# A change to a kernel

A Trainium2 kernel in raw Bass. Each change is traced through the code before it is run; then its result is given, and at the end why.

## The inputs

From the reference program:

~~~python
D_MODEL = 1024
BATCH = 1
SEQ = 256
DEPTH = 1
MEM_LEN = 256
ROPE_THETA = 500000.0
EPS = 1e-6
NEG = -1e30
Q_BLOCK = 128
N_BRANCH = 3
BRANCH_WIDTH = 512
A_HEADS = 8
A_HEAD_DIM = 64
A_ROT = A_HEAD_DIM // 4
IDX_HEADS = 8
IDX_DIM = 64
IDX_ROT = IDX_DIM // 4
TOPK_MAX = 256
B_HEADS = 8
B_NOPE = 64
B_ROPE = 32
B_VDIM = 64
B_QK = B_NOPE + B_ROPE
B_Q_RANK = 384
B_KV_RANK = 256
M_HEADS = 4
M_HEAD_DIM = 128
SPLITS = (
    A_HEADS * A_HEAD_DIM,
    A_HEADS * A_HEAD_DIM,
    A_HEADS * A_HEAD_DIM,
    IDX_HEADS * IDX_DIM,
    IDX_DIM,
    IDX_HEADS,
    BRANCH_WIDTH,
    B_Q_RANK,
    B_KV_RANK,
    B_ROPE,
    BRANCH_WIDTH,
    M_HEADS * M_HEAD_DIM,
    BRANCH_WIDTH,
    N_BRANCH * D_MODEL,
)
D_IN = (4 * A_HEADS * A_HEAD_DIM + IDX_DIM + IDX_HEADS + BRANCH_WIDTH
        + B_Q_RANK + B_KV_RANK + B_ROPE + BRANCH_WIDTH
        + M_HEADS * M_HEAD_DIM + BRANCH_WIDTH + N_BRANCH * D_MODEL)
CHUNK = 64
DA_HEADS = 4
DA_QK_DIM = D_MODEL // 16
def setup_inputs(seed=0):
    out = dict(first_inputs(seed))
    for name, value in second_inputs(seed + 1).items():
        if name != "x":
            out[name + "_2"] = value
    return out
def setup_inputs(seed=0):
    import zlib
    import numpy as np
    out = dict(_drawn_inputs(seed))
    spreads = {}
    factors = {'g_qn_a': 4.446,
     'g_kn_a': 7.616,
     'g_cq': 5.809,
     'g_ckv': 5.054,
     'g_qn_b': 5.232,
     'g_kn_b': 5.168,
     'g_mem': 8.0,
     'g_qn_m': 6.777,
     'g_kn_m': 7.871,
     'da_out_norm_2': 2.77,
     'norm_cross_2': 8.0,
     'norm_mem_2': 4.029,
     'cross_q_norm_2': 8.0,
     'cross_k_norm_2': 5.317,
     'b_group_2': 28.64,
     'b_expert_2': 29.377,
     'gla_out_norm_2': 4.15,
     'norm_ffn_2': 8.0}
    for name, (base, spread) in spreads.items():
        noise = np.random.default_rng([zlib.crc32(name.encode()), seed]).standard_normal(out[name].shape)
        drawn = base * np.exp(spread * noise) if base else spread * noise
        out[name] = __import__('jax').numpy.asarray(drawn.astype(out[name].dtype))
    for name, factor in factors.items():
        out[name] = (out[name] * factor).astype(out[name].dtype)
    return out
~~~

## The kernel

This version passes the check below. Parts that the changes do not touch are left out, as marked.

~~~python
import math
from contextlib import ExitStack
import numpy as np
import concourse.bass as bass
from concourse import mybir
F32 = mybir.dt.float32
I32 = mybir.dt.int32
BF16 = mybir.dt.bfloat16
U32 = mybir.dt.uint32
ALU = mybir.AluOpType
ACT = mybir.ActivationFunctionType
AX_X = mybir.AxisListType.X
P = 128
D = 1024
S = 256
TT = S // P
KD = D // P
# ... lines 18 to 23 left out
N_EXPERTS = 32
N_GROUPS = 4
PER_GROUP = N_EXPERTS // N_GROUPS
D_EXPERT = 512
GROUP = 4
CAP = 128 // GROUP
GROUPS = N_EXPERTS // GROUP
# ... lines 31 to 33 left out
RING = 4
STREAM = 10
IN_QA, IN_KI, IN_ZA, IN_CQ, IN_CKV, IN_ZB, IN_QM, IN_ZM, IN_GATES = 0, 2048, 2120, 2632, 3016, 3304, 3816, 4328, 4840
PJ_QA, PJ_KA, PJ_VA, PJ_QI, PJ_KI, PJ_WI, PJ_CKV, PJ_KR, PJ_CQ, PJ_QM, PJ_W = 0, 512, 1024, 1536, 2048, 2112, 2120, 2376, 2408, 2792, 3304
GC_NORM, GC_MEM, GC_MIX, GC_CROSS, GC_MEM2, GC_CQ, GC_CKV, GC_GATEB, GC_N = 0, 8, 16, 24, 32, 40, 43, 45, 47
GB_A, GB_B, GB_M, GB_DA, GB_DAO, GB_GLAO, GB_X, GB_ROUTE, GB_LAM, GB_N = 0, 128, 320, 576, 704, 832, 960, 1472, 1508, 1764
def two_block_layer(nc, A, out):
    ctx = ExitStack()
    with ctx:
        def sb(name, cols, dt=F32, parts=P):
            return ctx.enter_context(nc.sbuf_tensor(name, [parts, cols], dt))
        def sem(name):
            return ctx.enter_context(nc.semaphore(name))
        ring = sb("ring", RING * SLOT)
        PJ = sb("PJ", 2 * SLOT)
        BIG1 = sb("BIG1", 3072 + 1024 + TT * D)
        ZT = BIG1[:, 0:3072]
        PT = BIG1[:, 3072:4096]
        X = BIG1[:, 4096:6144]
        BIG2 = sb("BIG2", TT * D + 768 + TT * S + KD * S)
        R3 = BIG2[:, 0:2048]
        IX = BIG2[:, 2048:2816]
        SEL = BIG2[:, 2816:3328]
        XT = BIG2[:, 3328:5376]
        R1 = sb("R1", TT * D)
        R2 = sb("R2", KD * S)
        R4 = sb("R4", 1536)
        R5 = sb("R5", 4096)
        SQE = sb("SQE", SLOT)
        ident = sb("ident", P)
        causal = sb("causal", S)
        past = sb("past", P)
# ... lines 66 to 72 stand in the diff
        GC = sb("GC", GC_N)
        GF = sb("GF", KD)
        GB = sb("GB", GB_N)
        pos_i = sb("pos_i", TT, I32)
        trig = PJ[:, 7936:8128]
        iota_i = trig[:, 0:64].bitcast(I32)
        GW = PJ[0:16, 7680:7936]
        GRT = R4[0:16, 0:S]
        WR = R4[:, 0:KD * 36]
        RT = R4[:, 512:1056]
        SQ = SQE[:, 0:2048]
        SME = SQE[:, 2048:4096]
        SM, EX = SME[:, 0:1024], SME[:, 1024:2048]
        GR = EX[0:GC_N, 512:640]
        ROT = PT[:, 0:512]
        MS = sb("MS", 32)
        NW = sb("NW", 4 * 32)
        NWI = sb("NWI", 32, I32)
        RS = sb("RS", 32)
        SMALL = sb("SMALL", 80)
        FLAG = sb("FLAG", 1, I32)
        slots = [ring[:, i * SLOT:(i + 1) * SLOT] for i in range(RING)] + [PJ[:, 0:SLOT], PJ[:, SLOT:2 * SLOT]]
        def v2(t, n=D):
            return t[:, 0:TT * n].rearrange("p (t n) -> p t n", t=TT)
        def kt(ap, k):
            return ap.rearrange("p (k s) -> p k s", k=k)
        X3, R1v, R3v = v2(X), v2(R1), v2(R3)
        ZTv = v2(ZT)
        XT3, R2T = kt(XT[:, :], KD), kt(R2[:, :], KD)
        PJ3 = PJ[:, 0:TT * PJ_W].rearrange("p (t n) -> p t n", t=TT)
        QB = R4[:, :].rearrange("p (t n) -> p t n", t=TT)
        KB = R2[:, 0:1536].rearrange("p (t h d) -> p t h d", t=TT, h=8)
        KNB = R3[:, 0:1024].rearrange("p (t h d) -> p t h d", t=TT, h=8)
        VB = R3[:, 1024:2048].rearrange("p (t h d) -> p t h d", t=TT, h=8)
        CQT, CKVT = kt(R2[:, 0:768], 3), kt(R2[:, 768:1280], 2)
        YT = kt(ZT[:, :], 12)
        QPAD = kt(R5[:, 0:2048], 8)
        KT4 = kt(R5[:, 2048:3072], 4)
        KIT = R5[:, 2048:2304]
        QBT, KBT = kt(R5[:, 0:2048], 8), kt(R5[:, 2048:4096], 8)
        QMT, KMT = kt(R5[:, 0:1024], 4), kt(R5[:, 1024:2048], 4)
# ... lines 114 to 116 left out
        KNZ, KPZ, QLZ = (kt(ZT[:, i * 1024:(i + 1) * 1024], 4) for i in range(3))
        QP, QN, KE = (kt(PJ[:, 5120 + i * 512:5632 + i * 512], 2) for i in range(3))
# ... lines 119 to 121 left out
        LZ, LA, LG_, LSUM = (T[:, i * 512:(i + 1) * 512] for T in (SM, EX) for i in range(2))
# ... lines 123 to 126 left out
        CQ8, CK8 = kt(R5[:, 0:2048], 8), kt(R5[:, 2048:4096], 8)
# ... lines 128 to 146 left out
        M_xt = kt(R1[:, 0:1024], KD)
        M_o, M_gated, M_hid = R2[:, 0:1024], R2[:, 1024:1536], R2[:, 1536:2048]
        M_hidt, M_place = kt(R3[:, 0:512], 4), R3[:, 512:768]
        M_pick, M_gpick = (R3[:, 768 + i * 256:1024 + i * 256].rearrange("p (t n) -> p t n", t=TT) for i in range(2))
        spare = [R5[:, :], SQE[:, :], BIG2[:, 1280:5376], BIG1[:, 2048:6144]]
        OUT = v2(R1)
        ACC = [ctx.enter_context(nc.psum_tensor(f"ACC{i}", [P, 1024], F32)) for i in range(2)]
        AUX = [ctx.enter_context(nc.psum_tensor(f"AUX{i}", [P, 512], F32)) for i in range(4)]
# ... lines 155 to 180 left out
        masked = sem("masked")
        exped = sem("exped")
        normed = sem("normed")
        tanh_ready = sem("tanh_ready")
        merged_ready = sem("merged_ready")
        lambda_dots = sem("lambda_dots")
        lambda_exp = sem("lambda_exp")
        decay_a = sem("decay_a")
        decay_e = sem("decay_e")
        gla_products = sem("gla_products")
        gla_padded = sem("gla_padded")
        mix_ready = sem("mix_ready")
        route_work = sem("route_work")
        route_exp = sem("route_exp")
        route_ready = sem("route_ready")
        rank_ready = sem("rank_ready")
        flag_ready = sem("flag_ready")
        dve_steps = sem("dve_steps")
        act_steps = sem("act_steps")
        pool_steps = sem("pool_steps")
        x_in_sum = sem("x_in_sum")
        moe_landed = [sem(f"moe_landed{i}") for i in range(STREAM)]
        moe_picks = sem("moe_picks")
        moe_gathered = sem("moe_gathered")
        moe_input = sem("moe_input")
# ... lines 206 to 217 stand in the diff
        all_input = sem("all_input")
        all_gate = sem("all_gate")
        all_tanh = sem("all_tanh")
        all_gated = sem("all_gated")
        all_hidden = sem("all_hidden")
# ... lines 223 to 231 stand in the diff
        def cols(w, a, b, k=KD):
            return w.rearrange("(k p) n -> p k n", p=P)[:, 0:k, a:b]
        W1, W2 = A["w_in"][0], A["w_in_2"][0]
        chunks = [
            ("mk", 512, [(0, cols(A["w_mem_kv"][0], 0, 512))]),
            ("mv", 512, [(0, cols(A["w_mem_kv"][0], 512, 1024))]),
            ("cq", 384, [(0, cols(W1, IN_CQ, IN_CQ + 384))]),
            ("small", 360, [(0, cols(W1, IN_KI, IN_KI + 72)), (72, cols(W1, IN_CKV, IN_CKV + 288))]),
            ("qi", 512, [(0, cols(W1, 1536, 2048))]),
            ("uq", 768, [(0, cols(A["w_uq"][0], 0, 768, 3))]),
            ("ukv", 1024, [(0, cols(A["w_ukv"][0], 0, 1024, 2))]),
            ("qa", 512, [(0, cols(W1, 0, 512))]),
            ("ka", 512, [(0, cols(W1, 512, 1024))]),
            ("va", 512, [(0, cols(W1, 1024, 1536))]),
            ("za", 512, [(0, cols(W1, IN_ZA, IN_ZA + 512))]),
            ("zb", 512, [(0, cols(W1, IN_ZB, IN_ZB + 512))]),
            ("qm", 512, [(0, cols(W1, IN_QM, IN_QM + 512))]),
            ("zm", 512, [(0, cols(W1, IN_ZM, IN_ZM + 512))]),
        ]
        for n in range(3):
            for h in range(2):
                chunks.append((f"gate{n}{h}", 512, [(0, cols(W1, IN_GATES + n * D + h * 512, IN_GATES + n * D + h * 512 + 512))]))
            chunks.append((f"wb{n}", 1024, [(0, cols(A["w_branch"][0, n], 0, 1024, 4))]))
        for h in range(2):
# ... lines 256 to 287 left out
        def wait_full(eng, key):
            if key in acc_no:
                n = acc_no[key]
                eng.wait_ge(acc_full[n % 2], n // 2 + 1)
                return ACC[n % 2]
            b, n = aux_no[key]
            eng.wait_ge(aux_full[b], n + 1)
            return AUX[b]
# ... lines 296 to 360 left out
        WG, WU, WD = (A[n][0] for n in ("w_e_gate_2", "w_e_up_2", "w_e_down_2"))
        stream = [slots[4], slots[5]] + [slots[chunk_at[name] % RING] for name in ("wcq0", "wcq1")] + spare[0:2] + [
            slots[chunk_at[name] % RING] for name in ("wco0", "wco1")] + spare[2:4]
        def load_no(g, kind, e):
            return (g * 3 + kind) * GROUP + e
        all_gates, all_down = [kt(stream[i], KD) for i in range(2)], kt(stream[2], 4)
        block = ctx.enter_context(nc.Block())
        @block.tensor
        def _(pe):
            def acc(key):
# ... lines 371 to 374 left out
                return ACC[n % 2], acc_full[n % 2]
            def aux(b, key):
# ... lines 377 to 381 left out
                return AUX[b], aux_full[b]
# ... lines 383 to 441 left out
            def attend(name, a=0, b=None):
                score, value, dims = branches[name]
                U = len(units[name])
                for s in range(a, U + 3 if b is None else b):
# ... lines 446 to 466 left out
                    if s >= 3:
# ... lines 468 to 473 left out
                        for d in range(dims):
                            for j in range(nk // P):
                                first, last = j == 0, j == nk // P - 1
                                if name == "DA":
                                    mm = nc.tensor.matmul(bank[:, 0:P], p[:, j * P:(j + 1) * P], value(j, h, d),
                                                          start=first, stop=last)
                                elif name in ("A", "B"):
                                    for i in range(2):
                                        mm = nc.tensor.matmul(bank[64 * i:64 * i + 64, i * P:(i + 1) * P],
                                                              value(j, h, d)[:, 64 * i:64 * i + 64],
                                                              p[:, j * 256 + i * P:j * 256 + (i + 1) * P],
                                                              start=first, stop=last)
                                else:
                                    mm = nc.tensor.matmul(bank[:, d * 256:(d + 1) * 256], value(j, h, d),
                                                          p[:, j * 256:(j + 1) * 256], start=first, stop=last)
# ... lines 489 to 662 left out
            for t in range(TT):
                bank, full = aux(3, ("gla", t))
                for h in range(4):
                    o = bank[:, h * P:(h + 1) * P]
                    nc.tensor.matmul(o, ATT[:, t, h, :], GV[:, t, h * P:(h + 1) * P], start=True, stop=False,
                                     skip_group_check=True)
                    for c in range(2):
                        if 2 * t + c:
                            mm = nc.tensor.matmul(bank[64 * c:64 * c + 64, h * P:(h + 1) * P],
                                                  QLZ[:, h, t * P + 64 * c:t * P + 64 * c + 64],
                                                  ST[:, 2 * t + c - 1, h // 2, :], start=False, stop=(c == 1),
                                                  skip_group_check=True)
# ... lines 675 to 717 left out
            for t in range(TT):
                bank, full = acc(("wco", t))
                for head in range(4):
# ... lines 721 to 726 left out
                    for h in range(2):
                        wait_chunk(f"wco{h}")
                        for i in (2 * head, 2 * head + 1):
                            mm = nc.tensor.matmul(bank[:, h * 512:(h + 1) * 512], XT3[:, i, t * P:(t + 1) * P],
                                                  slot_of(f"wco{h}")[:, i, :], start=(i == 0), stop=(i == KD - 1),
                                                  skip_group_check=True)
# ... lines 733 to 738 left out
            def start_sum(t):
                wait_drained(pe, ("wco", t))
                for h in range(2):
                    mm = nc.tensor.matmul(ACC[t][:, h * 512:(h + 1) * 512], ident[:, :], X3[:, t, h * 512:(h + 1) * 512],
                                          start=True, stop=False, skip_group_check=True)
                return mm
            for t in range(TT):
                if t:
                    start_sum(0)
                    turn_rows("x3", 4, [1], spread=0)
                wait_turned("x3", [t])
                for i in range(KD):
                    mm = nc.tensor.matmul(bank[:, 36 * t:36 * t + 36], XT3[:, i, t * P:(t + 1) * P], WR3[:, i, :],
                                          start=(i == 0), stop=(i == KD - 1))
            mm.then_inc(full, 1)
            start_sum(1).then_inc(x_in_sum, 1)
            pe.wait_ge(route_ready, 1)
            bank, full = aux(1, "ranks")
            nc.tensor.matmul(bank[:, 0:32], before[:, :], R_sel[:, 0, :], start=True, stop=True)
            nc.tensor.matmul(bank[:, 32:64], before[:, :], R_sel[:, 1, :], start=True, stop=False)
            nc.tensor.matmul(bank[:, 32:64], ones[:, :], R_sel[:, 0, :], start=False, stop=True)
            nc.tensor.matmul(bank[:, 64:96], ones[:, :], R_sel[:, 0, :], start=True, stop=False)
            nc.tensor.matmul(bank[:, 64:96], ones[:, :], R_sel[:, 1, :], start=False, stop=True).then_inc(full, 1)
            def gather():
                for k in range(KD):
                    for t in range(TT):
                        mm = nc.tensor.matmul(AUX[k // 4][:, (k % 4) * P:(k % 4 + 1) * P], ZTv[:, t, k * P:(k + 1) * P],
                                              M_pick[:, t, :], start=(t == 0), stop=(t == TT - 1))
                mm.then_inc(moe_gathered, 1)
            def wait_weights(g, kind, e):
                n = load_no(g, kind, e)
                pe.wait_ge(moe_landed[n % STREAM], 16 * (n // STREAM + 1))
                return stream[n % STREAM]
            def expert_rows(bank, g, kind, done):
                w = [kt(wait_weights(g, kind, e), KD) for e in range(GROUP)]
                for k in range(KD):
                    for e in range(GROUP):
                        r = slice(CAP * e, CAP * e + CAP)
                        mm = nc.tensor.matmul(bank[r, :], M_xt[:, k, r], w[e][:, k, :], start=(k == 0), stop=(k == KD - 1))
                mm.then_inc(done, 1)
            pe.wait_ge(moe_picks, 1)
            wait_drained(pe, "router")
            wait_drained(pe, "ranks")
            gather()
            for g in range(GROUPS):
                pe.wait_ge(moe_input, g + 1)
                expert_rows(AUX[2], g, 0, moe_gate)
                expert_rows(AUX[3], g, 1, moe_up)
                if g + 1 < GROUPS:
                    pe.wait_ge(moe_picks, g + 2)
                    gather()
                pe.wait_ge(moe_hidden, g + 1)
                for j in range(4):
                    mm = nc.tensor.transpose(AUX[2][:, j * P:(j + 1) * P], M_hid[:, j * P:(j + 1) * P], ident[:, :])
                mm.then_inc(moe_turned, 1)
                for t in range(TT):
                    mm = nc.tensor.transpose(AUX[3][:, t * P:(t + 1) * P], M_gpick[:, t, :], ident[:, :])
# ... lines 796 to 814 stand in the diff
                pe.wait_ge(moe_input, GROUPS)
                for h in range(2):
                    pe.wait_ge(moe_out[h], GROUPS)
                for t in range(TT):
                    for g in range(2):
                        for j, src in enumerate(jobs["x3", t, g]):
                            mm = nc.tensor.transpose(AUX[2 * t + g][:, j * P:(j + 1) * P], src, ident[:, :])
                mm.then_inc(all_rows_turned, 1)
                pe.wait_ge(all_input, 1)
                with pe.Fori(0, N_EXPERTS) as e:
                    for s in range(3):
                        pe.wait_ge(all_landed[s], e * 16 + 16)
                    for t in range(TT):
                        for k in range(KD):
                            nc.tensor.matmul(AUX[0][:, :], XT3[:, k, t * P:(t + 1) * P], all_gates[0][:, k, :],
                                             start=(k == 0), stop=(k == KD - 1))
                        for k in range(KD):
                            mm = nc.tensor.matmul(AUX[1][:, :], XT3[:, k, t * P:(t + 1) * P], all_gates[1][:, k, :],
                                                  start=(k == 0), stop=(k == KD - 1))
                        mm.then_inc(all_gate, 1)
                        pe.wait_ge(all_hidden, e * 2 + t + 1)
                        for j in range(4):
                            mm = nc.tensor.transpose(AUX[2][:, j * P:(j + 1) * P], M_hid[:, j * P:(j + 1) * P], ident[:, :])
                        mm.then_inc(all_turned, 1)
                        pe.wait_ge(all_hidden_t, e * 2 + t + 1)
# ... lines 840 to 853 stand in the diff
            for dst, src in gains:
                sp.dma_start(dst, src).then_inc(gains_landed, 16)
            for c, (name, width, parts) in enumerate(chunks):
                if c >= RING:
                    wait_full(sp, last_job[chunks[c - RING][0]])
                for first, src in parts:
                    k, n = src.shape[1], src.shape[2]
                    dst = slot_of(name)[:, 0:k, first:first + n]
                    sp.dma_start(dst, src).then_inc(slot_landed[c % RING], 16)
                if c == 0:
                    sp.dma_start(X3, rows(A["x"])).then_inc(x_landed, 16)
                if c == RING - 1:
                    for dst, src in small:
                        sp.dma_start(dst, src, allow_slow_non_contiguous=dst.dtype == I32).then_inc(small_landed, 16)
                if name == "wout0":
                    wait_full(sp, ("merged", 1, 1))
                    wait_full(sp, ("merged", 1, 0))
                    sp.dma_start(R1v, rows(A["mem_2"])).then_inc(mem2_landed, 16)
            wait_full(sp, ("mix", 1, 1))
            wait_full(sp, ("mix", 1, 0))
            for name, a, b in (("w_group_2", 0, 4), ("w_expert_2", 4, 36)):
                sp.dma_start(kt(WR, KD)[:, :, a:b], A[name][0].rearrange("(p k) n -> p k n", k=KD)).then_inc(router_landed, 16)
            for g in range(GROUPS):
                for kind, w in enumerate((WG, WU, WD)):
                    for e in range(GROUP):
                        n = load_no(g, kind, e)
                        if n in (2, 3):
                            wait_full(sp, last_job[f"wcq{n - 2}"])
                        elif n == 4:
                            wait_full(sp, ("S", first_unit["C"] + 3))
                            wait_full(sp, ("T", first_unit["C"] + 3))
                        elif n in (6, 7):
                            wait_full(sp, last_job[f"wco{n - 6}"])
                        elif n == 8:
# ... lines 888 to 900 stand in the diff
                    srcs = [w[bass.ds(e, 1), :, :].rearrange("e (p k) n -> p (e k) n", p=P) for w in (WG, WU, WD)]
                    sp.wait_ge(all_gate, e * 2)
                    sp.dma_start(all_gates[0], srcs[0]).then_inc(all_landed[0], 16)
# ... lines 904 to 913 stand in the diff
            def link(ins):
                steps[0] += 1
                ins.then_inc(pool_steps, 1)
                pool.wait_ge(pool_steps, steps[0])
            g = nc.gpsimd
            g.memset(ident[:, :], 0.0)
            g.memset(causal[:, :], 0.0)
            g.memset(past[:, :], 1.0)
# ... lines 922 to 928 stand in the diff
            g.tensor_copy(iota[:, :], iota_i[:, :])
            g.affine_select(out=ident[:, :], in_=ident[:, :], compare_op=ALU.not_equal, fill=1.0, base=0,
                            pattern=[[-1, P]], channel_multiplier=1)
            g.affine_select(out=causal[:, 128:256], in_=causal[:, 128:256], compare_op=ALU.is_ge, fill=NEG, base=0,
                            pattern=[[-1, P]], channel_multiplier=1)
            g.affine_select(out=past[:, :], in_=past[:, :], compare_op=ALU.is_ge, fill=0.0, base=0,
                            pattern=[[1, P]], channel_multiplier=-1)
            g.affine_select(out=future[:, :], in_=future[:, :], compare_op=ALU.is_gt, fill=0.0, base=0,
                            pattern=[[-1, P]], channel_multiplier=1)
            link(g.affine_select(out=before[:, :], in_=before[:, :], compare_op=ALU.is_gt, fill=0.0, base=0,
                                 pattern=[[1, P]], channel_multiplier=-1))
            link(g.memset(past[0:64, 64:128], 0.0))
            link(g.memset(future[64:128, 0:64], 0.0))
            g.tensor_scalar(pref[:, 0:8], iota[:, 0:8], -1.0, 8.0, ALU.mult, ALU.add)
            g.tensor_scalar(pref[:, 8:12], iota[:, 0:4], -1.0, 4.0, ALU.mult, ALU.add).then_inc(consts_ready, 1)
            g.memset(QPAD, 0.0).then_inc(pads_cleared, 1)
            def rope(view, t, off, half, step, groups):
                x = view[:, :, off:off + 2 * half].rearrange("p g (a d) -> p g a d", a=2)
                tab = [trig[:, c + 16 * t:c + 16 * t + 16].rearrange("p (d s) -> p d s", s=step)[:, :, 0]
                       .unsqueeze(1).unsqueeze(1).broadcast_to([P, groups, 2, half]) for c in (160, 128)]
                n = groups * 2 * half
                xc, xs = (ROT[:, i * 256:i * 256 + n].rearrange("p (g a d) -> p g a d", g=groups, a=2) for i in range(2))
                g.tensor_tensor(xc, x, tab[0], ALU.mult)
                link(g.tensor_tensor(xs, x, tab[1], ALU.mult))
                g.tensor_tensor(x[:, :, 0, :], xc[:, :, 0, :], xs[:, :, 1, :], ALU.subtract)
# ... lines 954 to 961 left out
            for t in range(TT):
                for i in range(2):
                    last = g.tensor_copy(EX[:, t * P + 64 * i:t * P + 64 * i + 64], PJ3[:, t, PJ_KI:PJ_KI + 64])
            last.then_inc(roped, 1)
            wait_drained(pool, "ukv0")
            wait_drained(pool, "ukv1")
            for t in range(TT):
                g.tensor_copy(KB[:, t, :, 0:64], KNB[:, t, :, :])
                last = g.tensor_copy(KB[:, t, :, 64:96],
                                     PJ3[:, t, PJ_KR:PJ_KR + 32].unsqueeze(1).broadcast_to([P, 8, 32]))
            last.then_inc(kb_joined, 1)
# ... lines 973 to 985 left out
            link(g.memset(causal[:, 128:256], 0.0))
            g.memset(causal[0:64, 192:256], NEG).then_inc(pads_cleared, 1)
# ... lines 988 to 992 left out
            g.tensor_tensor(QP, kt(GQ, 2), kt(EP, 2), ALU.mult)
            g.tensor_tensor(QN, kt(GQ, 2), kt(EN, 2), ALU.mult)
            g.tensor_tensor(KE, kt(GK, 2), kt(EE, 2), ALU.mult).then_inc(gla_products, 1)
        @block.scalar
        def _(act):
            a_ = nc.scalar
# ... lines 999 to 1003 left out
            def square_rows(n, src, junk, ready, tiles=range(TT)):
                for r in ready:
                    wait_drained(act, r) if r in acc_no else act.wait_ge(*r)
                for t in tiles:
                    last = a_.activation(junk[:, t, :], src[:, t, :], ACT.Square, scale=D ** -0.5,
                                         accum_out=SMALL[:, 64 + t:65 + t])
                last.then_inc(rows_squared, 1)
            sq_calls = [0]
            def square_heads(src, dst, w):
# ... lines 1013 to 1015 left out
                a_.activation(dst, src, ACT.Square, scale=w ** -0.5).then_inc(squares_ready, 1)
            def drain(key, pairs):
                bank = wait_full(act, key)
                for dst, src in pairs:
                    last = a_.activation(dst, src(bank), ACT.Copy)
                last.then_inc(free_sem(key), 1)
# ... lines 1022 to 1032 left out
            def soften(name, a=0, b=None):
                U = len(units[name])
                for s in range(a, U + 2 if b is None else b):
                    if s < U:
# ... lines 1037 to 1040 left out
                        for i in range(2):
                            last = a_.activation(e[:, i, :], e[:, i, :], ACT.Exp, bias=stat(u, 0)[:, i:i + 1],
                                                 accum_out=stat(u, 1)[:, i:i + 1])
                        last.then_inc(exped, 1)
                    if s >= 2:
# ... lines 1046 to 1051 left out
                        a_.activation(buf(PT, u)[:, 0:n], bank[:, 0:n], ACT.Copy).then_inc(free_sem(("T", u)), 1)
# ... lines 1053 to 1057 left out
            a_.activation(trig[:, 128:192], trig[:, 64:128], ACT.Sin).then_inc(trig_ready, 1)
            def drain_mem(key, c):
                bank = wait_full(act, key)
                for t in range(TT):
                    last = a_.activation(R1v[:, t, c:c + 512], bank[:, t * 512:(t + 1) * 512], ACT.Copy,
                                         scale=SMALL[:, 74 + t:75 + t])
                last.then_inc(free_sem(key), 1)
# ... lines 1065 to 1073 left out
            for t in range(TT):
                for j, (c, w) in enumerate(((PJ_CQ, 384), (PJ_CKV, 256))):
                    junk = ((SM[:, 0:384], SM[:, 384:640]), (SM[:, 640:1024], EX[:, 768:1024]))[t][j]
                    last = a_.activation(junk, PJ3[:, t, c:c + w], ACT.Square, scale=w ** -0.5,
                                         accum_out=SMALL[:, 68 + 2 * t + j:69 + 2 * t + j])
            last.then_inc(rows_squared, 1)
# ... lines 1080 to 1095 left out
            for n in range(8):
# ... lines 1097 to 1100 left out
                a_.activation(buf(SM, n)[:, 0:2 * nk], bank[:, 0:2 * nk], ACT.Relu).then_inc(free_sem(("dots", n)), 1)
# ... lines 1102 to 1106 left out
            def tanh_of(key, dst, cols_=lambda b: b[:, :], done=None):
                bank = wait_full(act, key)
                a_.activation(dst, cols_(bank), ACT.Tanh, scale=0.5).then_inc(done or tanh_ready, 1)
# ... lines 1110 to 1147 left out
            a_.activation(GQ, bank[:, 0:512], ACT.Copy, scale=64 ** -0.5)
            a_.activation(GK, bank[:, 512:1024], ACT.Copy).then_inc(free_sem("gqk"), 1)
            bank = wait_full(act, "gate_z")
            for h in range(2):
                last = a_.activation(LZ[:, h * S:(h + 1) * S], bank[:, h * S:(h + 1) * S], ACT.Identity,
                                     bias=GC[:, GC_GATEB + h:GC_GATEB + h + 1])
            last.then_inc(free_sem("gate_z"), 1)
            wait_drained(act, "gate_z")
            link(a_.activation(LA, LZ, ACT.Abs))
            link(a_.activation(LA, LA, ACT.Exp, scale=-1.0))
            a_.activation(LA, LA, ACT.Ln, bias=1.0).then_inc(decay_a, 1)
# ... lines 1159 to 1163 left out
            a_.activation(EP, LC, ACT.Exp)
            a_.activation(EN, LC, ACT.Exp, scale=-1.0)
            a_.activation(EE, LE, ACT.Exp)
            a_.activation(EL, LSUM, ACT.Exp).then_inc(decay_e, 1)
# ... lines 1168 to 1175 left out
            a_.activation(SMALL[:, 50:52], SMALL[:, 48:50], ACT.Exp).then_inc(lambda_exp, 1)
# ... lines 1177 to 1193 left out
                    drain_turned(("mix", t, h), XT3[:, 4 * h:4 * h + 4, :], 4)
            drain("ckv3", by_token(R3v, 512))
            square_heads(R1[:, :], SQ[:, :], 256)
            for t in range(TT):
                square_rows(4, X3, ZTv, [("wo", t)], [t])
            CQN = v2(R2)
            for t in range(TT):
                for h in range(2):
                    key = ("wcq", t, h)
                    bank = wait_full(act, key)
                    square_heads(bank[:, 0:512], SQ[:, t * D + h * 512:t * D + h * 512 + 512], 256)
                    drain(key, [(CQN[:, t, h * 512:(h + 1) * 512], lambda b: b[:, 0:512])])
                if t:
                    for k in range(TT):
                        for h in range(2):
                            drain_turned(("xk", k, h), CK8[:, 4 * h:4 * h + 4, :], 4)
                for h in range(2):
                    drain_turned(("xq", t, h), CQ8[:, 4 * h:4 * h + 4, :], 4)
            soften("C")
            for t in range(TT):
                square_rows(5, X3, ZTv, [("wco", t)], [t])
            act.wait_ge(route_exp, 1)
            a_.activation(R_exp, R_dif, ACT.Exp).then_inc(route_exp, 1)
            for g in range(GROUPS):
                act.wait_ge(moe_gate, g + 1)
# ... lines 1219 to 1235 stand in the diff
            steps = [0]
            def link(ins):
                steps[0] += 1
                ins.then_inc(dve_steps, 1)
                dve.wait_ge(dve_steps, steps[0])
            def rsqrt(n, src):
                x, y, a, b = (NW[:, i * 32:i * 32 + n] for i in range(4))
                link(v.tensor_scalar(x, src, EPS, None, ALU.add))
                link(v.tensor_scalar(NWI[:, 0:n], x.bitcast(I32), 1, None, ALU.logical_shift_right))
                seed = v.tensor_scalar(y.bitcast(I32), NWI[:, 0:n], -1.0, RSQRT_SEED, ALU.mult, ALU.add)
                if n > 1:
                    link(seed)
                if n == 1:
                    link(v.tensor_scalar(a, x, -0.5, None, ALU.mult))
                for k in range(3):
                    if n == 1:
                        link(v.scalar_tensor_tensor(out=b, in0=y, scalar=y, in1=a, op0=ALU.mult, op1=ALU.mult))
                    else:
                        link(v.tensor_tensor(a, y, y, ALU.mult))
                        link(v.scalar_tensor_tensor(out=b, in0=a, scalar=-0.5, in1=x, op0=ALU.mult, op1=ALU.mult))
                    dst = RS[:, 0:n] if k == 2 else y
                    link(v.scalar_tensor_tensor(out=dst, in0=b, scalar=1.5, in1=y, op0=ALU.add, op1=ALU.mult))
            def norm_rows(n, src, dst, squared):
                dve.wait_ge(rows_squared, squared)
# ... lines 1260 to 1295 left out
            def mask_scores(name, u, t, h):
# ... lines 1297 to 1302 left out
                mask = {"A": None if t is None else SEL3[:, t or 0, 0:nk], "B": causal[:, S - nk:S],
                        "DA": causal[:, S - nk:S]}.get(name)
# ... lines 1305 to 1429 left out
            for t in range(TT):
                nk = keys_of(t)
                ins = v.tensor_tensor(IX3[:, t, 0:nk], IX3[:, t, 0:nk], causal[:, S - nk:S], ALU.add)
# ... lines 1433 to 1445 left out
            for t in range(TT):
                nk = keys_of(t)
                ins = v.tensor_tensor(SEL3[:, t, 0:nk], IX3[:, t, 0:nk], causal[:, S - nk:S], ALU.add)
# ... lines 1449 to 1530 left out
            for dst, a, b in ((KNZ, GK, EN), (KPZ, GK, EP), (QLZ, GQ, EL)):
                for i in range(2):
                    r = slice(64 * i, 64 * i + 64)
                    ins = v.tensor_tensor(dst.rearrange("p (h i) q -> p h i q", i=2)[r, :, i, :], kt(a, 2)[r], kt(b, 2)[r],
# ... lines 1535 to 1651 left out
            v.tensor_copy(FLAG[:, :], R_m[:, 0:1]).then_inc(flag_ready, 1)
# ... lines 1653 to 1659 left out
            pl = iota[:, 0:CAP].unsqueeze(1).broadcast_to([P, GROUP, CAP])
            permuted = M_hid.rearrange("q (k p) -> q p k", k=4)
            def picks(dst, t, g):
                return v.tensor_tensor(dst[:, t, :].rearrange("p (e c) -> p e c", e=GROUP), pl,
                                       R_rank[:, t, GROUP * g:GROUP * g + GROUP].unsqueeze(2).broadcast_to([P, GROUP, CAP]),
                                       ALU.is_equal)
            def take_input(g):
                dve.wait_ge(moe_gathered, g + 1)
                for h in range(2):
                    ins = v.tensor_tensor(M_xt[:, 4 * h:4 * h + 4, :], AUX[h][:, :].rearrange("p (k c) -> p k c", k=4),
                                          GF[:, 4 * h:4 * h + 4].unsqueeze(2).broadcast_to([P, 4, P]), ALU.mult)
                ins.then_inc(moe_input, 1)
            picks(M_pick, 0, 0)
            picks(M_pick, 1, 0).then_inc(moe_picks, 1)
            take_input(0)
            for g in range(GROUPS):
                if g:
                    dve.wait_ge(moe_picks_turned, g)
                picks(M_gpick, 0, g)
                link(picks(M_gpick, 1, g))
                for t in range(TT):
                    view = M_gpick[:, t, :].rearrange("p (e c) -> p e c", e=GROUP)
                    ins = v.tensor_tensor(view, view, R_gate[:, t, GROUP * g:GROUP * g + GROUP].unsqueeze(2).broadcast_to(
                        [P, GROUP, CAP]), ALU.mult)
                if g + 1 < GROUPS:
                    picks(M_pick, 0, g + 1)
                    picks(M_pick, 1, g + 1).then_inc(moe_picks, 1)
                dve.wait_ge(moe_tanh, g + 1)
                link(v.scalar_tensor_tensor(out=M_gated, in0=M_gated, scalar=1.0, in1=AUX[2][:, :], op0=ALU.add, op1=ALU.mult))
                dve.wait_ge(moe_up, g + 1)
                v.scalar_tensor_tensor(out=permuted, in0=M_gated.rearrange("q (p k) -> q p k", k=4), scalar=0.5,
                                       in1=AUX[3][:, :].rearrange("q (p k) -> q p k", k=4), op0=ALU.mult,
                                       op1=ALU.mult).then_inc(moe_hidden, 1)
                if g + 1 < GROUPS:
# ... lines 1694 to 1701 stand in the diff
                    for h in range(2):
                        ins = v.tensor_tensor(XT3[:, 4 * h:4 * h + 4, t * P:(t + 1) * P],
                                              AUX[2 * t + h][:, :].rearrange("p (k q) -> p k q", k=4),
                                              GF[:, 4 * h:4 * h + 4].unsqueeze(2).broadcast_to([P, 4, P]), ALU.mult)
                ins.then_inc(all_input, 1)
                with dve.Fori(0, N_EXPERTS) as e:
                    for t in range(TT):
                        dve.wait_ge(all_tanh, e * 2 + t + 1)
                        v.scalar_tensor_tensor(out=M_gated, in0=M_gated, scalar=1.0, in1=AUX[0][:, :], op0=ALU.add,
                                               op1=ALU.mult).then_inc(all_gated, 1)
                        dve.wait_ge(all_gated, e * 2 + t + 1)
                        v.scalar_tensor_tensor(out=permuted, in0=M_gated.rearrange("q (p k) -> q p k", k=4),
                                               scalar=R_over[:, t, bass.ds(e, 1)],
                                               in1=AUX[1][:, :].rearrange("q (p k) -> q p k", k=4),
# ... lines 1716 to 1723 stand in the diff
        "gla_gate_w_2", "gla_gate_b_2", "gla_out_norm_2", "w_o_2", "norm_cross_2", "norm_mem_2", "w_cq_2", "w_ckv_2",
        "cross_q_norm_2", "cross_k_norm_2", "w_co_2", "norm_ffn_2", "w_group_2", "b_group_2", "w_expert_2", "b_expert_2",
        "w_e_gate_2", "w_e_up_2", "w_e_down_2"]
def kernel(**inputs):
    import numpy as _np
    import concourse.bacc as _bacc
    from concourse import mybir as _mybir
    from concourse.bass_utils import run_bass_kernel_spmd as _run
    nc = _bacc.Bacc("TRN2", target_bir_lowering=False, num_devices=1)
    arrays, args = {}, {}
    for name in _INS:
        a = _np.ascontiguousarray(inputs[name])
        arrays[f"in_{name}_dram"] = a
        args[name] = nc.dram_tensor(f"in_{name}_dram", a.shape, _mybir.dt.from_np(a.dtype), kind="ExternalInput").ap()
    out = nc.dram_tensor("out_0_dram", (1, S, D), F32, kind="ExternalOutput").ap()
    two_block_layer(nc, args, out)
    r = _run(nc, [arrays], core_ids=[0])
    return r.results[0]["out_0_dram"]
~~~

## The check

Each version is built for the chip and then run in the instruction-level simulator with its race detector on. The run must end, and the outputs must be finite and agree with the reference within bounds. A version can fail by a data race, a semaphore race, a deadlock, NaN or inf, wrong values, a read of memory that it has not written, or a refusal by the build. The simulator fills memory that was never written with NaN and refuses most reads of bytes that still belong to an earlier tile.

## Change 1, to the kernel above

~~~diff
--- before.py
+++ after.py
@@ -66,7 +66,6 @@
         future = sb("future", P)
         before = sb("before", P)
         ones = sb("ones", P)
-        zeros = sb("zeros", P)
         iota = sb("iota", 64)
         pref = sb("pref", 16)
         freq = sb("freq", 16)
@@ -206,12 +205,13 @@
         moe_gate = sem("moe_gate")
         moe_up = sem("moe_up")
         moe_tanh = sem("moe_tanh")
+        row_landed = [sem(f"row_landed{k}") for k in range(4)]
         moe_hidden = sem("moe_hidden")
         moe_turned = sem("moe_turned")
         moe_picks_turned = sem("moe_picks_turned")
         moe_hidden_t = sem("moe_hidden_t")
         moe_picks_t = sem("moe_picks_t")
-        moe_down = sem("moe_down")
+        moe_down = [sem(f"moe_down{h}") for h in range(2)]
         moe_out = [sem(f"moe_out{h}") for h in range(2)]
         all_landed = [sem(f"all_landed{i}") for i in range(3)]
         all_rows_turned = sem("all_rows_turned")
@@ -223,9 +223,8 @@
         all_turned = sem("all_turned")
         all_hidden_t = sem("all_hidden_t")
         all_added = sem("all_added")
-        y_done = sem("y_done")
-        out_ready = sem("out_ready")
-        out_ready2 = sem("out_ready2")
+        y_done = [sem(f"y_done{h}") for h in range(2)]
+        out_ready = [sem(f"out_ready{t}") for t in range(TT)]
         router_landed = sem("router_landed")
         stored = sem("stored")
         rows = lambda ap: ap[0].rearrange("(t p) n -> p t n", p=P)
@@ -796,19 +795,28 @@
                 mm.then_inc(moe_picks_turned, 1)
                 pe.wait_ge(moe_hidden_t, g + 1)
                 pe.wait_ge(moe_picks_t, g + 1)
-                w = [kt(wait_weights(g, 2, e), 4) for e in range(GROUP)]
+                if g < GROUPS - 1:
+                    w = [kt(wait_weights(g, 2, e), 4) for e in range(GROUP)]
+                else:
+                    w = [kt(stream[load_no(g, 2, e) % STREAM], 4) for e in range(GROUP)]
                 for k in range(4):
+                    if g == GROUPS - 1:
+                        pe.wait_ge(row_landed[k], 16 * GROUP)
                     for h in range(2):
                         for e in range(GROUP):
                             r = slice(CAP * e, CAP * e + CAP)
                             mm = nc.tensor.matmul(AUX[2 + h][r, :], M_hidt[:, k, r], w[e][:, k, h * 512:(h + 1) * 512],
                                                   start=(k == 0), stop=(k == 3))
-                mm.then_inc(moe_down, 1)
+                        if k == 3:
+                            mm.then_inc(moe_down[h], 1)
                 for h in range(2):
                     pe.wait_ge(moe_out[h], g + 1)
                     for t in range(TT):
-                        nc.tensor.matmul(ACC[t][:, h * 512:(h + 1) * 512], M_place[:, t * P:(t + 1) * P],
-                                         M_o[:, h * 512:(h + 1) * 512], start=False, stop=False, skip_group_check=True)
+                        last = g == GROUPS - 1
+                        mm = nc.tensor.matmul(ACC[t][:, h * 512:(h + 1) * 512], M_place[:, t * P:(t + 1) * P],
+                                              M_o[:, h * 512:(h + 1) * 512], start=False, stop=last, skip_group_check=True)
+                        if last:
+                            mm.then_inc(y_done[h], 1)
             pe.wait_ge(flag_ready, 1)
             fullest = pe.value_load(FLAG[0:1, 0:1])
             with pe.If(fullest > CAP):
@@ -840,14 +848,9 @@
                         for k in range(4):
                             for h in range(2):
                                 mm = nc.tensor.matmul(ACC[t][:, h * 512:(h + 1) * 512], M_hidt[:, k, :],
-                                                      all_down[:, k, h * 512:(h + 1) * 512], start=False, stop=False,
+                                                      all_down[:, k, h * 512:(h + 1) * 512], start=False, stop=(k == 3),
                                                       skip_group_check=True)
                         mm.then_inc(all_added, 1)
-            for t in range(TT):
-                for h in range(2):
-                    mm = nc.tensor.matmul(ACC[t][:, h * 512:(h + 1) * 512], zeros[:, 0:64].bitcast(BF16),
-                                          causal[:, :].bitcast(BF16), start=False, stop=True, skip_group_check=True)
-            mm.then_inc(y_done, 1)
         @block.sync
         def _(sp):
             sp.dma_start(R1v, rows(A["mem"])).then_inc(mem_landed, 16)
@@ -888,13 +891,20 @@
                             sp.wait_ge(x_in_sum, 1)
                         elif n >= STREAM:
                             before_g, before_kind = (n - STREAM) // GROUP // 3, (n - STREAM) // GROUP % 3
-                            sp.wait_ge((moe_gate, moe_up, moe_down)[before_kind], before_g + 1)
-                        sp.dma_start(stream[n % STREAM], w[g * GROUP + e].rearrange("(p k) n -> p (k n)", p=P)).then_inc(
-                            moe_landed[n % STREAM], 16)
+                            sp.wait_ge((moe_gate, moe_up, moe_down[1])[before_kind], before_g + 1)
+                        if (g, kind) != (GROUPS - 1, 2):
+                            sp.dma_start(stream[n % STREAM], w[g * GROUP + e].rearrange("(p k) n -> p (k n)", p=P)).then_inc(
+                                moe_landed[n % STREAM], 16)
+            for k in range(4):
+                for e in range(GROUP):
+                    n = load_no(GROUPS - 1, 2, e)
+                    sp.dma_start(kt(stream[n % STREAM], 4)[:, k, :],
+                                 WD[(GROUPS - 1) * GROUP + e].rearrange("(p k) n -> p k n", p=P)[:, k, :]).then_inc(
+                        row_landed[k], 16)
             sp.wait_ge(flag_ready, 1)
             fullest = sp.value_load(FLAG[0:1, 0:1])
             with sp.If(fullest > CAP):
-                sp.wait_ge(moe_down, GROUPS)
+                sp.wait_ge(moe_down[1], GROUPS)
                 for w, dst, landed in ((WG, all_gates[0], 0), (WU, all_gates[1], 1), (WD, all_down, 2)):
                     sp.dma_start(dst, w[0].rearrange("(p k) n -> p k n", p=P)).then_inc(all_landed[landed], 16)
                 with sp.Fori(1, N_EXPERTS) as e:
@@ -904,10 +914,12 @@
                     sp.dma_start(all_gates[1], srcs[1]).then_inc(all_landed[1], 16)
                     sp.wait_ge(all_added, e * 2)
                     sp.dma_start(all_down, srcs[2]).then_inc(all_landed[2], 16)
-            for t in range(TT):
-                sp.wait_ge((out_ready, out_ready2)[t], 1)
-                sp.dma_start(out[0, t * P:(t + 1) * P, :], OUT[:, t, :]).then_inc(stored, 16)
-            sp.wait_ge(stored, 16 * TT)
+            for h in range(2):
+                for t in range(TT):
+                    sp.wait_ge(out_ready[t], h + 1)
+                    sp.dma_start(out[0, t * P:(t + 1) * P, h * 512:(h + 1) * 512],
+                                 OUT[:, t, h * 512:(h + 1) * 512]).then_inc(stored, 16)
+            sp.wait_ge(stored, 32 * TT)
         @block.gpsimd
         def _(pool):
             steps = [0]
@@ -922,7 +934,6 @@
             g.memset(future[:, :], 1.0)
             g.memset(before[:, :], 1.0)
             g.memset(ones[:, :], 1.0)
-            g.memset(zeros[:, :], 0.0)
             for j in range(16):
                 g.memset(freq[:, j:j + 1], float(np.float32(THETA) ** np.float32(-j / 16)))
             link(g.iota(iota_i[:, :], pattern=[[1, 64]], base=0, channel_multiplier=0))
@@ -1219,17 +1230,21 @@
                 a_.activation(M_gated, AUX[2][:, :], ACT.Tanh, scale=0.5).then_inc(moe_tanh, 1)
                 act.wait_ge(moe_picks_turned, g + 1)
                 a_.activation(M_place, AUX[3][:, 0:256], ACT.Copy).then_inc(moe_picks_t, 1)
-                act.wait_ge(moe_down, g + 1)
-                for h in range(2):
+                if g == 0:
+                    act.wait_ge(flag_ready, 1)
+                    fullest = act.value_load(FLAG[0:1, 0:1])
+                for h in range(2 if g < GROUPS - 1 else 1):
+                    act.wait_ge(moe_down[h], g + 1)
                     a_.activation(M_o[:, h * 512:(h + 1) * 512], AUX[2 + h][:, :], ACT.Copy).then_inc(moe_out[h], 1)
-            act.wait_ge(flag_ready, 1)
-            fullest = act.value_load(FLAG[0:1, 0:1])
             with act.If(fullest > CAP):
                 with act.Fori(0, N_EXPERTS * TT) as u:
                     act.wait_ge(all_gate, u + 1)
                     a_.activation(M_gated, AUX[0][:, :], ACT.Tanh, scale=0.5).then_inc(all_tanh, 1)
-            act.wait_ge(y_done, 1)
-            a_.activation(OUT[:, 1, :], ACC[1][:, :], ACT.Copy).then_inc(out_ready2, 1)
+                act.wait_ge(all_added, N_EXPERTS * TT)
+            for h in range(2):
+                act.wait_ge(y_done[h], 1)
+                a_.activation(OUT[:, 0, h * 512:(h + 1) * 512], ACC[0][:, h * 512:(h + 1) * 512],
+                              ACT.Copy).then_inc(out_ready[0], 1)
         @block.vector
         def _(dve):
             v = nc.vector
@@ -1694,8 +1709,11 @@
                     take_input(g + 1)
                 dve.wait_ge(moe_turned, g + 1)
                 v.tensor_copy(M_hidt, AUX[2][:, :].rearrange("p (k c) -> p k c", k=4)).then_inc(moe_hidden_t, 1)
-            dve.wait_ge(flag_ready, 1)
-            fullest = dve.value_load(FLAG[0:1, 0:1])
+                if g == 0:
+                    dve.wait_ge(flag_ready, 1)
+                    fullest = dve.value_load(FLAG[0:1, 0:1])
+            dve.wait_ge(moe_down[1], GROUPS)
+            v.tensor_copy(M_o[:, 512:1024], AUX[3][:, :]).then_inc(moe_out[1], 1)
             with dve.If(fullest > CAP):
                 dve.wait_ge(all_rows_turned, 1)
                 for t in range(TT):
@@ -1716,8 +1734,10 @@
                                                op0=ALU.mult, op1=ALU.mult).then_inc(all_hidden, 1)
                         dve.wait_ge(all_turned, e * 2 + t + 1)
                         v.tensor_copy(M_hidt, AUX[2][:, :].rearrange("p (k c) -> p k c", k=4)).then_inc(all_hidden_t, 1)
-            dve.wait_ge(y_done, 1)
-            v.tensor_copy(OUT[:, 0, :], ACC[0][:, :]).then_inc(out_ready, 1)
+                dve.wait_ge(all_added, N_EXPERTS * TT)
+            for h in range(2):
+                dve.wait_ge(y_done[h], 2)
+                v.tensor_copy(OUT[:, 1, h * 512:(h + 1) * 512], ACC[1][:, h * 512:(h + 1) * 512]).then_inc(out_ready[1], 1)
 _INS = ["x", "mem", "positions", "g_norm", "w_in", "g_qn_a", "g_kn_a", "g_cq", "g_ckv", "w_uq", "w_ukv", "g_qn_b",
         "g_kn_b", "g_mem", "w_mem_kv", "g_qn_m", "g_kn_m", "w_branch", "w_out", "mem_2", "norm_mix_2", "w_in_2",
         "da_q_norm_2", "da_k_norm_2", "lambda_q1_2", "lambda_k1_2", "lambda_q2_2", "lambda_k2_2", "da_out_norm_2",
~~~

### Trace

1. The hunks, in order.
- The SBUF tensor `zeros` goes.
- Semaphores: `row_landed[0..3]` is new; `moe_down` and `y_done` become pairs by half h; `out_ready` becomes a pair by t.
- PE, last group: down-projection waits on `row_landed[k]`, `moe_down[h]` increments at k == 3, and the place matmul carries `stop=last` and increments `y_done[h]`.
- PE overflow branch: `stop=(k == 3)`. The final zero matmuls go.
- SP: group 7's down weights load by row k; the overflow wait uses `moe_down[1]`; output is stored in four pieces.
- Pool: the memset of `zeros` goes.
- ACT: FLAG is read at g == 0; the last group drains only h = 0; ACT writes `OUT[:, 0]`.
- DVE: FLAG is read at g == 0; the last half of `M_o` and `OUT[:, 1]` move here.

2. Does a name lose its definition? The printed uses of `zeros` are the allocation, the memset and the final matmul, and all three go. `out_ready2` goes with both its printed uses. `moe_down` is indexed at every printed use: the PE increment, the SP tuple, the overflow wait, ACT and DVE. Left-out lines cannot be searched. SBUF shrinks by 512 bytes per partition. Semaphores grow by 4 + 1 + 1 + (2 - 2) = 6. The total is not printed in full, but the printed names stay below the 256 on the core, of which some are reserved.

3. Row loads: are the waits for slot reuse kept? GROUPS = 8, so n = (7*3+2)*4 + e = 92..95, in slots 2, 3, 4, 5. The waits still run inside the n loop; only the `dma_start` is skipped. For n = 92 and 93, n - 10 = 82 and 83, giving group 6 kind 2: `moe_down[1] >= 7`. For 94 and 95, 84 and 85 give group 7 kind 0: `moe_gate >= 8`. All four waits precede all sixteen DMAs. Does `moe_down[1]` at 7 cover every read of group 6's weights? It sits on the last matmul of k = 3, h = 1, and the Trainium skill's TensorE page states that matmuls start and complete in program order, so yes.

4. Could those waits deadlock? `moe_gate` = 8 needs loads 84..87 and `moe_input` 8, neither of which depends on 92..95. Loads 88..91 for the up projection are issued earlier in the SP stream. No cycle arises.

5. Shapes and counts of the row loads. WD per expert is [512, 1024]; "(p k) n -> p k n" with p = 128 gives k = 4, and `[:, k, :]` is [128, 1024]. The destination `kt(stream, 4)[:, k, :]` is [128, 1024]. The old copy "p (k n)" put row k at columns k*1024, the same layout. Each `row_landed[k]` gets four DMAs of 16, and PE waits for 64, the full total. Several DMAs share the semaphore, but only the complete sum is awaited, so a partial count cannot pass. No wait on `moe_landed` remains for n = 92..95; slot 2's last wait is for n = 82 at 16*9 = 144, reached by nine loads. PE reads only `w[e][:, k, :]` after row k.

6. Splitting `moe_down`. At k = 3, h = 0, the increment sits on the e = 3 matmul into AUX[2]. ACT then reads AUX[2] while PE writes AUX[3]: separate banks. Does PE overwrite AUX[2] early in the next group? PE first waits `moe_out[h] >= g + 1` for both halves before `expert_rows` of g + 1. Closed.

7. `moe_out[1]` now has two incrementing engines: is that a semaphore race? ACT gives increments 1..7 for g = 0..6. DVE gives the eighth after `dve.wait_ge(moe_down[1], GROUPS)`. `moe_down[1]` = 8 is raised by PE in group 7, after PE itself waited `moe_out[1] >= 7` in group 6. So ACT's seventh increment and PE's wait for 7 both precede DVE's increment. In group 7 ACT's range is 1, so it adds none to `moe_out[1]`. PE's wait for 8 is met exactly once.

8. DVE's write of `M_o[:, 512:1024]`: is the group-6 reader done? The place matmuls of group 6 precede group 7's matmuls on PE, and the same chain orders ACT's group-6 write before it. ACT writes only columns 0:512 meanwhile. AUX[3] was last read by ACT for `M_place`, and PE waited `moe_picks_t` before writing over it. DVE reaches the copy after raising `moe_hidden_t` to 8, which PE needs first, so it cannot block itself.

9. Moved FLAG reads. FLAG is written by `v.tensor_copy(FLAG...)...then_inc(flag_ready, 1)` before DVE's group loop. ACT and DVE both wait for `flag_ready` at g == 0 and keep the value; every engine that loads it gets the same number. Nothing printed writes FLAG again.

10. ACC completion. In group 7, h = 0: t = 0 raises `y_done[0]` to 1, t = 1 to 2; h = 1 does the same on `y_done[1]`. ACT waits 1 and reads ACC[0] half h; DVE waits 2 and reads ACC[1] half h. Each half is 512 fp32 = 2 KiB, a whole bank. Is PE writing a bank being read? While ACT reads ACC[0] half 0, PE can write ACC[1] half 0, then ACC[0] half 1, then ACC[1] half 1. All are other banks. The place matmul covers 128 partitions and 512 columns with `stop=True` and `skip_group_check=True`, as the zero matmul did. `start_sum` began each half with `start=True`.

11. Overflow path. If taken, `y_done` is already met while PE still adds to ACC. Are the readers held? Both ACT and DVE end their branch with `wait_ge(all_added, N_EXPERTS * TT)` = 64, and PE raises `all_added` 32*2 times, the last on the h = 1, k = 3 matmul. The branch's first transposes overwrite AUX[0..3] only after `moe_out[h] >= GROUPS`, which now includes DVE's read of AUX[3]. SP reloads slots 0..2 after `moe_down[1] >= 8`, past all row reads. Matmuls with start=False after a stop carry `skip_group_check=True`.

12. Writers of OUT. `OUT[:, 0]` is R1[:, 0:1024], which is `M_xt`. ACT writes it where DVE formerly wrote. Last `M_xt` write: `take_input(7)`, then `moe_input`, then PE's group-7 reads, then `y_done`. Ordered. `OUT[:, 1]` is R1[:, 1024:2048], written by DVE after `y_done[h] >= 2`. Left-out aliases there were already overwritten after PE's last work, and the new wait lies after PE's group-7 reads too.

13. Stores. SP waits `out_ready[t] >= h + 1`; ACT raises `out_ready[0]` twice, DVE raises `out_ready[1]` twice, in h order on their own queues. The four pieces cover 2 × 2 of [128, 512]. `stored` reaches 64 = 32*TT.

14. Weighing. No fault was found. The riskiest new access is DVE's write of `M_o[:, 512:1024]` with its increment on a semaphore shared with ACT; `dve.wait_ge(moe_down[1], GROUPS)` closes it. Remaining doubt lies in left-out lines, such as another use of `zeros`. The forecast is that the version will pass.

Verdict before the run: it passes the check (chance of passing: 88 in 100).

### Result

The version passed the check. It also gave the right result on a Trainium2 chip.

## Why change 1 passed

A near version failed with a semaphore race:

~~~text
SemaphoreRace: PE (I-3016) waits for semaphore $159 moe_landed2 >= 160, which can be met by SP (I-3480) (incremented it to 160) and also by SP (I-3492) (incremented it to 208): on hardware the wait may pass after either.
~~~

From that version to this one:

~~~diff
--- before.py
+++ after.py
@@ -206,4 +206,5 @@
         moe_up = sem("moe_up")
         moe_tanh = sem("moe_tanh")
+        row_landed = [sem(f"row_landed{k}") for k in range(4)]
         moe_hidden = sem("moe_hidden")
         moe_turned = sem("moe_turned")
@@ -764,7 +765,7 @@
                                               M_pick[:, t, :], start=(t == 0), stop=(t == TT - 1))
                 mm.then_inc(moe_gathered, 1)
-            def wait_weights(g, kind, e, piece=1):
+            def wait_weights(g, kind, e):
                 n = load_no(g, kind, e)
-                pe.wait_ge(moe_landed[n % STREAM], 16 * (n // STREAM + piece))
+                pe.wait_ge(moe_landed[n % STREAM], 16 * (n // STREAM + 1))
                 return stream[n % STREAM]
             def expert_rows(bank, g, kind, done):
@@ -795,7 +796,11 @@
                 pe.wait_ge(moe_hidden_t, g + 1)
                 pe.wait_ge(moe_picks_t, g + 1)
-                pieces = 4 if g == GROUPS - 1 else 1
+                if g < GROUPS - 1:
+                    w = [kt(wait_weights(g, 2, e), 4) for e in range(GROUP)]
+                else:
+                    w = [kt(stream[load_no(g, 2, e) % STREAM], 4) for e in range(GROUP)]
                 for k in range(4):
-                    w = [kt(wait_weights(g, 2, e, min(k + 1, pieces)), 4) for e in range(GROUP)]
+                    if g == GROUPS - 1:
+                        pe.wait_ge(row_landed[k], 16 * GROUP)
                     for h in range(2):
                         for e in range(GROUP):
@@ -896,5 +901,5 @@
                     sp.dma_start(kt(stream[n % STREAM], 4)[:, k, :],
                                  WD[(GROUPS - 1) * GROUP + e].rearrange("(p k) n -> p k n", p=P)[:, k, :]).then_inc(
-                        moe_landed[n % STREAM], 16)
+                        row_landed[k], 16)
             sp.wait_ge(flag_ready, 1)
             fullest = sp.value_load(FLAG[0:1, 0:1])
~~~

The easiest place to break was the last group's down weights. They now arrive as sixteen DMAs, and the PE starts on row k before the later rows have landed.

In the near version the four row pieces of one expert shared one semaphore. Slot 2 holds n = 92, so the PE waited for 16*(9+1) = 160, then 176, 192 and 208, on `moe_landed2`. The message says that >= 160 can be met by I-3480 (to 160) and also by I-3492 (to 208). The ids differ by 12, three rows of four experts, so these are likely rows 0 and 3 of that expert.

The Trainium skill's DMA page gives the rule: the writes of DMAs through one engine are not ordered, and two in flight on one semaphore can fill each other's count. A count of 160 therefore need not mean that row 0 is there. By that page the near version could read stale weights on the chip (not run).

Here each row has its own semaphore. `row_landed[k]` gets one increment of 16 from each of four DMAs, and `pe.wait_ge(row_landed[k], 16 * GROUP)` asks for 64, the full sum. No other row adds to it, so only all four landings meet the wait. `moe_landed` of slot 2 now ends at 144, for n = 82, one load at a time.

The trace in hindsight. The forecast was right. Step 5 decided it: four DMAs of 16, a wait for 64, "only the complete sum is awaited". That is exactly the point at which the near version failed.

Step 14 ranked the shared `moe_out[1]` as the riskiest access; the near run points at the row loads instead, though step 7's ordering of ACT's seven increments before DVE's eighth stands in the code.

Step 2 rested on a semaphore total and uses of `zeros` that are not all printed, and step 12 partly on left-out aliases of R1. The build and pass settle these for the simulator, and the right chip result for that run. Whether any of these runs took the overflow branch is not printed.

To carry over. When one load is split into pieces so that a consumer can start early, check that each wait asks for the full sum of all DMAs on that semaphore that are ordered neither after the wait nor after the DMAs it counts. Among DMAs in flight together, an intermediate count does not name the piece that landed.
